# Hybrid convolution and gated-recurrence block with product-key expert feed-forward

A Trainium2 kernel in raw Bass, and a series of changes to it. Each change is traced through the code, then its result is given.

The kernel runs one sequence of 1024 tokens through a normalisation, a convolution and gated-recurrence mixer, an output projection with residual, a product-key expert layer and a final normalisation. Each phase is one or more `nc.Block()` sections in which SP, TensorE, ScalarE, VectorE and GpSimd run their own streams, many of them as `Fori` loops. Weights stream from HBM through small rings in SBUF, matmuls fill the eight banks of one `psum` tensor, and ScalarE or VectorE drain those banks into SBUF. Counting semaphores order each producer and consumer inside a block, and the block's end separates the phases. `top_experts` also counts VectorE's own steps with `step`, so that VectorE waits for its earlier results before it reads them.

## The inputs

The reference program's inputs, by name, type and shape:

~~~text
x: float32 [1, 1024, 1024]
norm_mix_g: float32 [1, 1024]
w_in: float32 [1, 1024, 3072]
conv_w: float32 [1, 31, 512]
conv_b: float32 [1, 512]
conv_norm_g: float32 [1, 512]
conv_norm_b: float32 [1, 512]
hgrn_lb_logits: float32 [2, 512]
hgrn_norm_g: float32 [1, 512]
w_out: float32 [1, 1024, 1024]
norm_ffn_g: float32 [1, 1024]
peer_w_query: float32 [1, 1024, 2048]
peer_sub_keys: float32 [1, 8, 2, 128, 128]
peer_u: float32 [1, 16384, 1024]
peer_v: float32 [1, 16384, 1024]
final_norm_g: float32 [1024]
~~~

## The kernel

This version passes the check below. Parts that the changes do not touch are left out, as marked.

~~~python
from contextlib import ExitStack
import concourse.bass as bass
from concourse import mybir
from concourse.bass import ds
P = 128
T = 1024
D = 1024
TB = T // P
KC = D // P
HALF = 512
NH = T // HALF
CG = 4
TAPS = 31
PAD = TAPS - 1
GROUP = 64
CHUNK = 64
LEVELS = 6
HEADS = 8
HP = 2 * HEADS
NK = 128
TOPK = 16
SEL = HEADS * TOPK
GT = 32
CPG = 4
GROUPS = NK // CPG
EPS = 1e-6
NEG = -3.0e38
ALU = mybir.AluOpType
ACT = mybir.ActivationFunctionType
F32 = mybir.dt.float32
BF16 = mybir.dt.bfloat16
U32 = mybir.dt.uint32
I32 = mybir.dt.int32
AX = mybir.AxisListType
PAR = {}
_at = 0
for _name, _n in (("mix_g", KC), ("ffn_g", KC), ("conv_w", CG * TAPS), ("conv_b", CG), ("conv_g", CG),
                  ("conv_nb", CG), ("hgrn_g", CG), ("lb0", CG), ("lb1", CG)):
    PAR[_name] = (_at, _at + _n)
    _at += _n
NPAR = _at
def norm_and_transpose(nc, sems, label, src, load, scaled, small, psum, ident, gain, dst, src_gate):
    loaded = [sems(f"{label}_x{t}") for t in range(TB)] if load is not None else None
    sq_done = sems(f"{label}_sq")
    ms_done = sems(f"{label}_ms")
    rms_done = sems(f"{label}_rms")
    rstd_done = sems(f"{label}_rstd")
    scaled_done = sems(f"{label}_scaled")
    tp_done = sems(f"{label}_tp")
    out_a = sems(f"{label}_out_a")
    out_v = sems(f"{label}_out_v")
    ss, ms, rms, rstd = (small[:, TB * i:TB * (i + 1)] for i in range(4))
    block = nc.Block()
    with block as blk:
        @blk.sync
        def _(sp):
            if load is not None:
                for t in range(TB):
                    sp.dma_start(src[:, t, :], load[t * P:(t + 1) * P, :]).then_inc(loaded[t], 16)
        @blk.scalar
        def _(act):
            for t in range(TB):
                if load is not None:
                    act.wait_ge(loaded[t], 16)
                act.activation(scaled[:, t, :], src[:, t, :], ACT.Square,
                               accum_out=ss[:, t:t + 1]).then_inc(sq_done, 1)
            act.wait_ge(ms_done, 1)
            act.activation(rms, ms, ACT.Sqrt).then_inc(rms_done, 1)
            for k in range(KC):
                act.wait_ge(tp_done, 2 * k + 1)
                act.activation(dst[:, k, 0:HALF], psum[:, (2 * k) % 4, :], ACT.Copy,
                               scale=gain[:, k:k + 1]).then_inc(out_a, 1)
        @blk.vector
        def _(dve):
            dve.wait_ge(sq_done, TB)
            dve.tensor_scalar(ms, ss, 1.0 / D, EPS, ALU.mult, ALU.add).then_inc(ms_done, 1)
            dve.wait_ge(rms_done, 1)
            dve.reciprocal(rstd, rms).then_inc(rstd_done, 1)
            dve.wait_ge(rstd_done, 1)
            for t in range(TB):
                dve.tensor_scalar(scaled[:, t, :], src[:, t, :], rstd[:, t:t + 1], None,
                                  ALU.mult).then_inc(scaled_done, 1)
            for k in range(KC):
                dve.wait_ge(tp_done, 2 * k + 2)
                dve.tensor_scalar(dst[:, k, HALF:T], psum[:, (2 * k + 1) % 4, :], gain[:, k:k + 1], None,
                                  ALU.mult).then_inc(out_v, 1)
        @blk.tensor
        def _(pe):
            for k in range(KC):
                for h, evacuated in ((0, out_a), (1, out_v)):
                    if k == 0:
                        pe.wait_ge(scaled_done, 4 * h + 4)
                    if k >= 2:
                        pe.wait_ge(evacuated, k - 1)
                    for j in range(4):
                        t = 4 * h + j
                        last = pe.transpose(psum[:, (2 * k + h) % 4, j * P:(j + 1) * P],
                                            scaled[:, t, k * P:(k + 1) * P], ident)
                    last.then_inc(tp_done, 1)
def hybrid_block(nc, x, const_f, const_b, const_m, params, w_stream, w_v, w_out, w_q, keys, u_t, v_t,
                 final_g, out, gates):
    top = ExitStack()
    with top:
        def sb(ctx, name, shape, dt):
            return ctx.enter_context(nc.sbuf_tensor(name, shape, dt))
        def sems(name):
            return top.enter_context(nc.semaphore(name))
        psum = top.enter_context(nc.psum_tensor("psum", [P, 8, HALF], F32))
        cf = sb(top, "cf", [P, 3 * P + TOPK], F32)
        ident, group_mean, head_mean = cf[:, 0:P], cf[:, P:2 * P], cf[:, 2 * P:3 * P]
        iota16 = cf[:, 3 * P:3 * P + TOPK]
        cb = sb(top, "cb", [P, P + T], BF16)
        iota128, restart = cb[:, 0:P], cb[:, P:P + T]
        par = sb(top, "par", [P, NPAR], F32)
        small = sb(top, "small", [P, 4 * TB], F32)
        lbs = sb(top, "lbs", [P, 8 * CG], F32)
        region_y = sb(top, "region_y", [P, 8, T], F32)
        region_x = sb(top, "region_x", [P, 8, T], F32)
        def param(name):
            return par[:, PAR[name][0]:PAR[name][1]]
        const_in = sems("const_in")
        with nc.Block() as blk:
            @blk.sync
            def _(sp):
                sp.dma_start(cf[:, :], const_f).then_inc(const_in, 16)
                sp.dma_start(cb[:, :], const_b).then_inc(const_in, 16)
                sp.dma_start(par[:, :], params).then_inc(const_in, 16)
                sp.wait_ge(const_in, 48)
        with ExitStack() as ctx:
            xin = sb(ctx, "xin", [P, TB, D], F32)
            scaled = sb(ctx, "scaled1", [P, TB, D], F32)
            norm_and_transpose(nc, sems, "n1", xin, x, scaled, small, psum, ident, param("mix_g"),
                               region_x, None)
        with ExitStack() as ctx:
            mixer(nc, ctx, sb, sems, psum, region_x, region_y, ident, group_mean, head_mean, restart, const_m,
                  param, lbs, w_stream, w_v)
        with ExitStack() as ctx:
            project_out(nc, ctx, sb, sems, psum, region_y, region_x, x, w_out)
        h_acc = region_x
        xh = region_y[:, 0:4, :].bitcast(BF16).rearrange("p a (b n) -> p (a b) n", b=2)
        xl = region_y[:, 4:8, :].bitcast(BF16).rearrange("p a (b n) -> p (a b) n", b=2)
        with ExitStack() as ctx:
            scores = sb(ctx, "scores", [P, TB, HP, NK], F32)
            with ExitStack() as inner:
                xn2 = sb(inner, "xn2", [P, KC, T], F32)
                scaled = scores[:, 0:4, :, :].rearrange("p a b n -> p (a b n)").rearrange(
                    "p (t n) -> p t n", t=TB)
                norm_and_transpose(nc, sems, "n2", h_acc, None, scaled, small, psum, ident,
                                   param("ffn_g"), xn2, None)
                queries(nc, inner, sb, sems, psum, xn2, xh, xl, w_q, keys, scores)
            with ExitStack() as inner:
                sel_t = sb(inner, "sel_t", [P, 3, T], F32)
                with ExitStack() as tk:
                    top_experts(nc, tk, sb, sems, psum, scores, ident, iota16, sel_t)
                with ExitStack() as gk:
                    dense_gates(nc, gk, sb, sems, psum, sel_t, iota128, gates)
        with ExitStack() as ctx:
            experts(nc, ctx, sb, sems, psum, xh, xl, h_acc, u_t, v_t, gates)
        with ExitStack() as ctx:
            final_norm(nc, ctx, sb, sems, h_acc, small, final_g, out)
def mixer(nc, ctx, sb, sems, psum, xn, y, ident, group_mean, head_mean, restart, const_m, param, lbs,
          w_stream, w_v):
    W_SLOTS = 2
    wr = sb(ctx, "w_ring", [P, W_SLOTS, D], F32)
    logf = sb(ctx, "logf", [P, CG, T], F32)
    key = sb(ctx, "key", [P, CG, T], F32)
    glu = sb(ctx, "glu", [P, CG, PAD + T], F32)
    qry = sb(ctx, "qry", [P, CG, T], F32)
    gte = sb(ctx, "gte", [P, CG, T], F32)
    val = sb(ctx, "val", [P, TB, HALF], F32)
    cm = sb(ctx, "cm", [P, (LEVELS + 1) * P], I32)
    wv = y[:, 4:8, :].rearrange("p a (b n) -> p (a b) n", b=2)
    lb, omlb = lbs[:, 0:CG], lbs[:, CG:2 * CG]
    tmp = [lbs[:, (2 + i) * CG:(3 + i) * CG] for i in range(6)]
    w_in = [sems(f"w_in{s}") for s in range(W_SLOTS)]
    wv_in = sems("wv_in")
    masks_in = sems("masks_in")
    proj = [sems(f"proj{b}") for b in range(4)]
    proj_out = [sems(f"proj_out{b}") for b in range(4)]
    val_mm = sems("val_mm")
    val_ok = sems("val_ok")
    pad_ok = sems("pad_ok")
    lb_step = sems("lb_step")
    lb_exp = sems("lb_exp")
    f_ok = sems("f_ok")
    ln_ok = sems("ln_ok")
    glu_ok = sems("glu_ok")
    conv = sems("conv")
    F_PAIRS, GATE_PAIRS, A_PAIRS, Q_PAIRS, G_PAIRS = (0, 2), (2, 4), (4, 6), (6, 8), (8, 10)
    with nc.Block() as blk:
        @blk.sync
        def _(sp):
            sp.dma_start(wv, w_v).then_inc(wv_in, 16)
            sp.dma_start(cm[:, :], const_m).then_inc(masks_in, 16)
            with sp.Fori(0, G_PAIRS[1]) as pair:
                for s in range(W_SLOTS):
                    sp.wait_ge(proj[2 * s + 1], pair)
                    sp.dma_start(wr[:, s, :], w_stream[ds(pair * W_SLOTS + s, 1), :, :].rearrange(
                        "a p n -> (a p) n")).then_inc(w_in[s], 16)
            sp.wait_ge(masks_in, 16)
        @blk.tensor
        def _(pe):
            def pairs(first, end):
                with pe.Fori(first, end) as pair:
                    for s in range(W_SLOTS):
                        pe.wait_ge(w_in[s], 16 * pair + 16)
                        for h in range(NH):
                            b = 2 * s + h
                            pe.wait_ge(proj_out[b], pair)
                            for k in range(KC):
                                last = pe.matmul(psum[:, b, :], wr[:, s, k * P:(k + 1) * P],
                                                 xn[:, k, h * HALF:(h + 1) * HALF],
                                                 start=(k == 0), stop=(k == KC - 1))
                            last.then_inc(proj[b], 1)
            pairs(F_PAIRS[0], A_PAIRS[1])
            pe.wait_ge(wv_in, 16)
            for t in range(TB):
                if t >= 4:
                    pe.wait_ge(val_ok, t - 3)
                for k in range(KC):
                    last = pe.matmul(psum[:, 4 + t % 4, :], xn[:, k, t * P:(t + 1) * P], wv[:, k, :],
                                     start=(k == 0), stop=(k == KC - 1))
                last.then_inc(val_mm, 1)
            pairs(Q_PAIRS[0], G_PAIRS[1])
        @blk.scalar
        def _(act):
            act.wait_ge(lb_step, 3)
            act.activation(tmp[2], tmp[1], ACT.Exp)
            act.activation(tmp[3], tmp[4], ACT.Exp).then_inc(lb_exp, 1)
            def each(pairs, base, body):
                with act.Fori(*pairs) as pair:
                    for s in range(W_SLOTS):
                        for h in range(NH):
                            b = 2 * s + h
                            act.wait_ge(proj[b], pair + 1)
                            body(psum[:, b, :], pair * W_SLOTS + (s - W_SLOTS * base), h).then_inc(proj_out[b], 1)
            def forget(ps, c, h):
                act.activation(logf[:, ds(c, 1), h * HALF:(h + 1) * HALF], ps, ACT.Sigmoid)
# ... lines 239 to 248 left out
            for t in range(TB):
                act.wait_ge(val_mm, t + 1)
                act.activation(val[:, t, :], psum[:, 4 + t % 4, :], ACT.Copy).then_inc(val_ok, 1)
            each(Q_PAIRS, Q_PAIRS[0], silu_to(qry))
            each(G_PAIRS, G_PAIRS[0], silu_to(gte))
        @blk.gpsimd
        def _(pool):
            pool.memset(glu[:, :, 0:PAD], 0.0).then_inc(pad_ok, 1)
            pool.wait_ge(lb_step, 7)
            for b in range(4):
                pool.wait_ge(proj_out[b], F_PAIRS[1])
            for c in range(CG):
                pool.tensor_scalar(logf[:, c, :], logf[:, c, :], omlb[:, c:c + 1], lb[:, c:c + 1],
                                   ALU.mult, ALU.add).then_inc(f_ok, 1)
                pool.tensor_scalar(key[:, c, :], key[:, c, :], omlb[:, c:c + 1], 1.0,
                                   ALU.mult, ALU.mult).then_inc(f_ok, 1)
        @blk.vector
        def _(dve):
            l0, l1 = param("lb0"), param("lb1")
            dve.tensor_tensor(tmp[0], l0, l1, ALU.max).then_inc(lb_step, 1)
            dve.wait_ge(lb_step, 1)
# ... lines 270 to 278 left out
            for b in range(4):
                dve.wait_ge(proj_out[b], GATE_PAIRS[1])
            with dve.Fori(*A_PAIRS) as pair:
                for s in range(W_SLOTS):
                    for h in range(NH):
                        b = 2 * s + h
                        dve.wait_ge(proj[b], pair + 1)
                        at = glu[:, ds(pair * W_SLOTS + (s - W_SLOTS * A_PAIRS[0]), 1),
                                 PAD + h * HALF:PAD + (h + 1) * HALF].rearrange("p a n -> p (a n)")
                        dve.tensor_tensor(at, at, psum[:, b, :], ALU.mult).then_inc(proj_out[b], 1)
            for c in range(CG):
                dve.wait_ge(ln_ok, c + 1)
                dve.tensor_tensor_scan(logf[:, c, :], restart, logf[:, c, :], 0.0, ALU.mult, ALU.add)
            dve.wait_ge(pad_ok, 1)
            for b in range(4):
                dve.wait_ge(proj_out[b], A_PAIRS[1])
            cw, cbias = param("conv_w"), param("conv_b")
            for c in range(CG):
                dve.tensor_scalar(y[:, c, :], glu[:, c, 0:T], cw[:, c * TAPS:c * TAPS + 1], cbias[:, c:c + 1],
# ... lines 298 to 305 left out
    def carve(n):
        flat = xn[:, :, :].rearrange("p a n -> p (a n)")
        used[0] += n
        return flat[:, used[0] - n:used[0]]
    lev = [carve(CG * P).rearrange("p (h t) -> p h t", h=CG) for _ in range(LEVELS)]
    k_end = carve(CG * P).rearrange("p (h t) -> p h t", h=CG)
    q_beg = carve(CG * P).rearrange("p (h t) -> p h t", h=CG)
# ... lines 313 to 318 left out
    LV = LEVELS
# ... lines 320 to 328 left out
    with nc.Block() as blk:
        @blk.vector
        def _(dve):
# ... lines 332 to 334 left out
            with dve.Fori(0, TB) as n:
# ... lines 336 to 359 left out
                for l in range(LV + 1):
                    dve.wait_ge(sc_mm, n * (LV + 1) + (l + 1))
                    dve.wait_ge(sc_ok, n * (LV + 1) + l)
                    dve.memset(decay[:, 0:1, 2:3], 0.0)
                    mask = cm[:, l * P:(l + 1) * P].rearrange("p (a t) -> p a t", a=1).to_broadcast([P, CG, P])
                    dve.copy_predicated(att, mask, bank(l % 2)).then_inc(sc_ok, 1)
                for c in range(2):
# ... lines 367 to 399 left out
        def _(pool):
            with pool.Fori(0, TB) as n:
                kb = key[:, :, ds(n * P, P)]
                pool.wait_ge(o_mm, 2 * n)
                pool.tensor_copy(v_blk, val[:, ds(n, 1), :].rearrange("p a (h t) -> p (a h) t", h=CG))
                pool.tensor_copy(k_blk, kb).then_inc(k_mul, 1)
                pool.wait_ge(k_mul, n * (LV + 2) + 1)
                for l in range(LV):
                    hs = CHUNK >> (l + 1)
                    pool.wait_ge(x_exp, n * (LV + 3) + (l + 1))
                    a = seg(lev[l], 2 * hs)[:, :, :, 0:hs]
                    pool.tensor_tensor(a, a, seg(k_blk, 2 * hs)[:, :, :, 0:hs], ALU.mult).then_inc(k_mul, 1)
                pool.wait_ge(x_exp, n * (LV + 3) + (LV + 1))
                pool.tensor_tensor(k_end, k_end, k_blk, ALU.mult).then_inc(k_mul, 1)
        @blk.tensor
        def _(pe):
            pe.wait_ge(init, 1)
            with pe.Fori(0, TB) as n:
# ... lines 418 to 433 left out
                for hh in range(CG):
                    last = pe.transpose(bank(2)[:, hh, :], k_end[:, hh, :], ident)
                last.then_inc(kt_mm, 1)
                pe.wait_ge(kt_ok, n + 1)
# ... lines 438 to 450 left out
                for c in range(2):
# ... lines 452 to 456 left out
                    last.then_inc(o_mm, 1)
    rt = xn[:, :, :].rearrange("p a (b n) -> p (a b) n", b=2)
    yt = y[:, :, :].rearrange("p a (b n) -> p (a b) n", b=2)
    N = 2 * 2 * CG
    CV = 2 * CG
# ... lines 462 to 464 left out
    with nc.Block() as blk:
        @blk.tensor
        def _(pe):
            with pe.Fori(0, CV // 4) as i:
                for j in range(4):
                    pe.wait_ge(mean_ok, 4 * i)
                    pe.matmul(psum[:, j, :], group_mean, yt[:, ds(4 * i + j, 1), :].rearrange("p a n -> p (a n)"),
                              start=True, stop=True).then_inc(mean_mm, 1)
            with pe.Fori(0, N // 4) as i:
                for j in range(4):
                    pe.wait_ge(sq_ok, 4 * i + j + 1)
                    pe.wait_ge(ms_ok, 4 * i)
                    sq = rt[:, ds(4 * i + j, 1), :].rearrange("p a n -> p (a n)")
                    pe.matmul(psum[:, j, :], group_mean, sq, start=True, stop=True)
                    pe.matmul(psum[:, 4 + j, :], head_mean, sq, start=True, stop=True).then_inc(ms_mm, 1)
        @blk.scalar
        def _(act):
            with act.Fori(0, N) as i:
                act.wait_ge(mean_ok, CV)
                act.activation(rt[:, ds(i, 1), :], yt[:, ds(i, 1), :], ACT.Square).then_inc(sq_ok, 1)
            with act.Fori(0, N) as i:
                act.wait_ge(ms_ok, i + 1)
                act.activation(rt[:, ds(i, 1), :], rt[:, ds(i, 1), :], ACT.Sqrt).then_inc(rt_ok, 1)
            g, b = param("conv_g"), param("conv_nb")
            for c in range(CG):
                act.wait_ge(ya_ok, 2 * c + 2)
                act.activation(y[:, c, :], y[:, c, :], ACT.Silu, scale=g[:, c:c + 1],
                               bias=b[:, c:c + 1]).then_inc(mix_done, 1)
        @blk.vector
        def _(dve):
# ... lines 495 to 509 left out
            with dve.Fori(0, N) as i:
                dve.wait_ge(rc_ok, i + 1)
                a = yt[:, ds(i, 1), :]
                dve.tensor_tensor(a, a, rt[:, ds(i, 1), :], ALU.mult).then_inc(ya_ok, 1)
            g = param("hgrn_g")
            for c in range(CG):
                dve.wait_ge(ya_ok, CV + 2 * c + 2)
# ... lines 517 to 523 left out
        def _(sp):
            sp.dma_start(wo[:, :, :], w_out.rearrange("(k p) n -> p k n", p=P)).then_inc(wo_in, 16)
            sp.dma_start(h_acc[:, :, :], x.rearrange("(t p) n -> p t n", p=P)).then_inc(x_in, 16)
        @blk.tensor
        def _(pe):
            pe.wait_ge(wo_in, 16)
            for i in range(2 * TB):
                t, h = i // 2, i % 2
                if i >= 8:
                    pe.wait_ge(h_ok, i - 7)
                for k in range(KC):
                    last = pe.matmul(psum[:, i % 8, :], y[:, k, t * P:(t + 1) * P],
                                     wo[:, k, h * HALF:(h + 1) * HALF], start=(k == 0), stop=(k == KC - 1))
                last.then_inc(o_mm, 1)
        @blk.vector
        def _(dve):
            dve.wait_ge(x_in, 16)
            for i in range(2 * TB):
                t, h = i // 2, i % 2
                dve.wait_ge(o_mm, i + 1)
                a = h_acc[:, t, h * HALF:(h + 1) * HALF]
                dve.tensor_tensor(a, a, psum[:, i % 8, :], ALU.add).then_inc(h_ok, 1)
def queries(nc, ctx, sb, sems, psum, xn2, xh, xl, w_q, keys, scores):
# ... lines 547 to 557 left out
    with nc.Block() as blk:
        @blk.sync
        def _(sp):
            sp.dma_start(kt[:, :, :], keys).then_inc(k_in, 16)
            with sp.Fori(0, HP // 2) as pair:
                for s in range(2):
                    sp.wait_ge(q_mm[2 * s + 1], pair)
                    sp.dma_start(wr[:, s, :], w_q[ds(pair * 2 + s, 1), :, :].rearrange(
                        "a p n -> (a p) n")).then_inc(w_in[s], 16)
        @blk.tensor
        def _(pe):
            pe.wait_ge(k_in, 16)
            with pe.Fori(0, HP // 2) as pair:
                for s in range(2):
                    pe.wait_ge(w_in[s], 16 * pair + 16)
                    for h in range(NH):
                        b = 2 * s + h
                        pe.wait_ge(q_ok[b], pair)
                        for k in range(KC):
                            last = pe.matmul(psum[:, b, :], wr[:, s, k * P:(k + 1) * P],
# ... lines 578 to 580 left out
                for s in range(2):
                    for h in range(NH):
                        b = 2 * s + h
                        pe.wait_ge(q_ok[b], pair + 1)
                        pe.wait_ge(s_ok[b], pair)
                        for j in range(4):
                            last = pe.matmul(psum[:, 4 + b, j * P:(j + 1) * P],
                                             qt[:, s, h * HALF + j * P:h * HALF + (j + 1) * P],
                                             kt[:, ds(2 * pair + s, 1), :].rearrange("p a n -> p (a n)"),
                                             start=True, stop=True)
                        last.then_inc(s_mm[b], 1)
        @blk.scalar
        def _(act):
            with act.Fori(0, HP // 2) as pair:
                for b in range(4):
                    act.wait_ge(q_mm[b], pair + 1)
                    act.wait_ge(s_mm[b], pair)
                    act.activation(qt[:, b // 2, (b % 2) * HALF:(b % 2 + 1) * HALF], psum[:, b, :],
                                   ACT.Copy).then_inc(q_ok[b], 1)
            for k in range(KC):
                act.activation(xh[:, k, :], xn2[:, k, :], ACT.Copy).then_inc(hi_ok, 1)
        @blk.gpsimd
        def _(pool):
            for k in range(KC):
                pool.wait_ge(hi_ok, k + 1)
                pool.tensor_tensor(xl[:, k, :], xn2[:, k, :], xh[:, k, :], ALU.subtract).then_inc(lo_ok, 1)
        @blk.vector
        def _(dve):
            with dve.Fori(0, HP // 2) as pair:
                for s in range(2):
                    for h in range(NH):
                        b = 2 * s + h
                        dve.wait_ge(s_mm[b], pair + 1)
                        dve.tensor_copy(scores[:, 4 * h:4 * h + 4, ds(2 * pair + s, 1), :].rearrange(
                            "p t a n -> p t (a n)"),
                            psum[:, 4 + b, :].rearrange("p (t n) -> p t n", t=4)).then_inc(s_ok[b], 1)
def top_experts(nc, ctx, sb, sems, psum, scores, ident, iota16, sel_t):
    sc = sb(ctx, "tk_sc", [P, HP, NK], F32)
    rest = sb(ctx, "tk_rest", [P, HP, NK], F32)
    best = sb(ctx, "tk_best", [P, HP, TOPK], F32)
    bidx = sb(ctx, "tk_bidx", [P, HP, TOPK], U32)
    bidf = sb(ctx, "tk_bidf", [P, HP, TOPK], F32)
    cand = sb(ctx, "tk_cand", [P, HEADS, TOPK * TOPK], F32)
    crest = sb(ctx, "tk_crest", [P, HEADS, TOPK * TOPK], F32)
    tops = sb(ctx, "tk_tops", [P, HEADS, TOPK], F32)
    ci = sb(ctx, "tk_ci", [P, HEADS, TOPK], U32)
    cab = sb(ctx, "tk_cab", [P, 2, SEL], U32)
    cabf = sb(ctx, "tk_cabf", [P, 2, SEL], F32)
    hit = sb(ctx, "tk_hit", [P, 2, SEL, TOPK], F32)
    sel = sb(ctx, "tk_sel", [P, 3, SEL], F32)
    ex = sb(ctx, "tk_ex", [P, HEADS, TOPK], F32)
    es = sb(ctx, "tk_es", [P, 2, HEADS], F32)
    sc_in, step, e_ok = sems("tk_in"), sems("tk_step"), sems("tk_e_ok")
    picked, found = sems("tk_picked"), sems("tk_found")
    tp, tp_ok = sems("tk_tp"), sems("tk_tp_ok")
    spare = sb(ctx, "tk_spare", [P, 2], F32)
    STEPS = 16
    EXP_IN = 12
    with nc.Block() as blk:
        @blk.scalar
        def _(act):
            with act.Fori(0, TB) as n:
                act.wait_ge(step, STEPS * n + 0)
                act.activation(sc[:, :, :], scores[:, ds(n, 1), :, :].rearrange("p a h n -> p (a h) n"),
                               ACT.Copy).then_inc(sc_in, 1)
                act.wait_ge(step, STEPS * n + EXP_IN)
                act.activation(ex[:, :, :], ex[:, :, :], ACT.Exp).then_inc(e_ok, 1)
                act.wait_ge(tp, n + 1)
                act.activation(sel_t[:, :, ds(n * P, P)], psum[:, 0, 0:3 * P].rearrange("p (a t) -> p a t", a=3),
                               ACT.Copy).then_inc(tp_ok, 1)
        @blk.vector
        def _(dve):
            with dve.Fori(0, TB) as n:
                done = [0]
                def then(ins):
                    done[0] += 1
                    ins.then_inc(step, 1)
                    dve.wait_ge(step, STEPS * n + done[0])
                    dve.memset(spare[:, 0:1], 0.0)
                dve.wait_ge(sc_in, n + 1)
                dve.memset(spare[:, 1:2], 0.0)
                for h in range(HP):
                    last = dve.max(best[:, h, 0:8], sc[:, h, :])
                then(last)
                for h in range(HP):
                    dve.match_replace(rest[:, h, :], best[:, h, 0:8], sc[:, h, :], NEG)
                    last = dve.max_index(bidx[:, h, 0:8], best[:, h, 0:8], sc[:, h, :])
                then(last)
                for h in range(HP):
                    last = dve.max(best[:, h, 8:16], rest[:, h, :])
                then(last)
                for h in range(HP):
                    last = dve.max_index(bidx[:, h, 8:16], best[:, h, 8:16], rest[:, h, :])
                then(last)
                two = best[:, :, :].rearrange("p (h a) k -> p h a k", a=2)
                a = two[:, :, 0:1, :].rearrange("p h a k -> p h k a").to_broadcast([P, HEADS, TOPK, TOPK])
                b = two[:, :, 1:2, :].to_broadcast([P, HEADS, TOPK, TOPK])
                dve.tensor_copy(bidf[:, :, :], bidx[:, :, :])
# ... lines 679 to 686 left out
                for h in range(HEADS):
                    last = dve.max(tops[:, h, 8:16], crest[:, h, :])
                then(last)
                for h in range(HEADS):
                    last = dve.max_index(ci[:, h, 8:16], tops[:, h, 8:16], crest[:, h, :])
                then(last)
                cflat = ci[:, :, :].rearrange("p h k -> p (h k)")
                dve.tensor_scalar(cab[:, 0, :], cflat, 4, None, ALU.logical_shift_right)
                then(dve.tensor_scalar(cab[:, 1, :], cflat, TOPK - 1, None, ALU.bitwise_and))
                then(dve.tensor_copy(cabf[:, :, :], cab[:, :, :]))
                for i in range(2):
                    rank = cabf[:, i, :].rearrange("p (k a) -> p k a", a=1).to_broadcast([P, SEL, TOPK])
                    last = dve.tensor_tensor(hit[:, i, :, :], rank, iota16.rearrange(
                        "p (a k) -> p a k", a=1).to_broadcast([P, SEL, TOPK]), ALU.is_equal)
                last.then_inc(picked, 1)
                then(dve.tensor_tensor(ex[:, :, :], tops[:, :, :],
                                       tops[:, :, 0:1].to_broadcast([P, HEADS, TOPK]), ALU.subtract))
                assert done[0] == EXP_IN
                dve.wait_ge(e_ok, n + 1)
                then(dve.reduce_sum(es[:, 0, :], ex[:, :, :], AX.X))
                then(dve.reciprocal(es[:, 1, :], es[:, 0, :]))
                dve.wait_ge(tp, n)
                then(dve.tensor_tensor(sel[:, 2, :].rearrange("p (h k) -> p h k", h=HEADS), ex[:, :, :],
                                       es[:, 1, :].rearrange("p (h a) -> p h a", a=1).to_broadcast(
                                           [P, HEADS, TOPK]), ALU.mult))
                dve.wait_ge(found, n + 1)
                then(dve.reduce_sum(sel[:, 0:2, :], hit[:, :, :, :], AX.X))
                assert done[0] == STEPS
        @blk.gpsimd
        def _(pool):
            with pool.Fori(0, TB) as n:
                pool.wait_ge(picked, n + 1)
                for i in range(2):
                    for h in range(HEADS):
                        idx = bidf[:, 2 * h + i:2 * h + i + 1, :].to_broadcast([P, TOPK, TOPK])
                        a = hit[:, i, h * TOPK:(h + 1) * TOPK, :]
                        last = pool.tensor_tensor(a, a, idx, ALU.mult)
                last.then_inc(found, 1)
        @blk.tensor
        def _(pe):
            with pe.Fori(0, TB) as n:
                pe.wait_ge(step, STEPS * n + STEPS)
                pe.wait_ge(tp_ok, n)
                for i in range(3):
                    last = pe.transpose(psum[:, 0, i * P:(i + 1) * P], sel[:, i, :], ident)
                last.then_inc(tp, 1)
def dense_gates(nc, ctx, sb, sems, psum, sel_t, iota128, gates):
    RING = 2
    NB = 4
    hot = sb(ctx, "hot", [P, RING, 4, 3, P], BF16)
    glo = sb(ctx, "glo", [P, T], F32)
    ghi = sb(ctx, "ghi", [P, T], BF16)
    tile = sb(ctx, "g_tile", [P, 2, NK, GT], F32)
    Q = GT // 4
    pre, hot_ok, g_mm, g_ok = sems("g_pre"), sems("hot_ok"), sems("g_mm"), sems("g_ok")
    g_st = [sems(f"g_st{i}") for i in range(2)]
    with nc.Block() as blk:
        @blk.vector
        def _(dve):
            dve.tensor_copy(ghi[:, :], sel_t[:, 2, :]).then_inc(pre, 1)
            dve.wait_ge(pre, 1)
            dve.tensor_tensor(glo[:, :], sel_t[:, 2, :], ghi[:, :], ALU.subtract).then_inc(pre, 1)
            dve.wait_ge(pre, 2)
            with dve.Fori(0, T // (4 * RING)) as i:
                for r in range(RING):
                    dve.wait_ge(g_mm, RING * i)
                    for j in range(4):
                        t = i * (4 * RING) + (4 * r + j)
                        i1 = sel_t[:, 0, ds(t, 1)]
                        i2 = sel_t[:, 1, ds(t, 1)]
                        dve.tensor_scalar(hot[:, r, j, 0, :], iota128, i1, None, ALU.is_equal)
                        dve.tensor_scalar(hot[:, r, j, 1, :], iota128, i2, sel_t[:, 2, ds(t, 1)],
                                          ALU.is_equal, ALU.mult)
                        last = dve.tensor_scalar(hot[:, r, j, 2, :], iota128, i2, glo[:, ds(t, 1)],
                                                 ALU.is_equal, ALU.mult)
                    last.then_inc(hot_ok, 1)
        @blk.tensor
        def _(pe):
            with pe.Fori(0, T // (4 * NB)) as i:
                for b in range(NB):
                    pe.wait_ge(hot_ok, NB * i + b + 1)
                    pe.wait_ge(g_ok, NB * i)
                    r = b % RING
                    for j in range(4):
                        for part in (1, 2):
                            last = pe.matmul(psum[:, b, j * P:(j + 1) * P], hot[:, r, j, 0, :],
                                             hot[:, r, j, part, :], start=(part == 1), stop=(part == 2))
                    last.then_inc(g_mm, 1)
        @blk.scalar
        def _(act):
            with act.Fori(0, T // (2 * GT)) as i:
                for u in range(2):
                    act.wait_ge(g_st[u], 16 * i)
                    for q in range(Q):
                        b = q % NB
                        act.wait_ge(g_mm, 2 * Q * i + u * Q + q + 1)
                        act.activation(tile[:, u, :, 4 * q:4 * q + 4].rearrange("p c t -> p t c"),
                                       psum[:, b, :].rearrange("p (t c) -> p t c", t=4),
                                       ACT.Copy).then_inc(g_ok, 1)
        @blk.sync
        def _(sp):
            with sp.Fori(0, T // (2 * GT)) as i:
                for u in range(2):
                    sp.wait_ge(g_ok, 2 * Q * i + (u + 1) * Q)
                    sp.dma_start(gates[ds(2 * i + u, 1), :, :].rearrange("a p n -> (a p) n"),
                                 tile[:, u, :, :].rearrange("p c t -> p (c t)")).then_inc(g_st[u], 16)
            for u in range(2):
                sp.wait_ge(g_st[u], 16 * T // (2 * GT))
def experts(nc, ctx, sb, sems, psum, xh, xl, h_acc, u_t, v_t, gates):
# ... lines 796 to 805 left out
    AB = 4
    U = 2 * CPG
    O = 2 * TB
# ... lines 809 to 814 left out
    FREE_STAGE, FREE_GE, FREE_W, FREE_Y, FREE_BANK = 2, 4, U, O, 4
    def slots(eng, slot):
        slot(0, 0)
        with eng.Fori(0, GROUPS // 2 - 1) as i:
            slot(2 * i + 1, 1)
            slot(2 * i + 2, 0)
# ... lines 821 to 825 left out
    with nc.Block() as blk:
# ... lines 827 to 888 left out
        def _(act):
            def split(stage, high, arrived, done, g, c):
                act.wait_ge(arrived[c % 2], g * (8 * CPG) + (16 * (c // 2) + 16))
                act.activation(high, stage[:, c % 2, :], ACT.Copy).then_inc(done, 1)
            def slot(g, par):
                for c in range(CPG):
# ... lines 895 to 911 left out
        def _(pool):
            def low(stage, high, lo, highs, done, g, c):
                pool.wait_ge(highs, g * CPG + (c + 1))
                pool.tensor_tensor(lo, stage[:, c % 2, :], high, ALU.subtract).then_inc(done, 1)
            def slot(g, par):
                for c in range(CPG):
                    for h in range(NH):
                        k = 2 * c + h
                        pool.wait_ge(a_hi, g * U + (k + 1))
                        pool.tensor_tensor(wl[:, par, c, h * HALF:(h + 1) * HALF], ge[:, k % 4, :],
                                           wh[:, par, c, h * HALF:(h + 1) * HALF],
                                           ALU.subtract).then_inc(a_lo, 1)
                    low(vf, vh[:, par, c, :], vl[:, par, c, :], v_hi, v_lo, g, c)
                    if not is_last(g):
                        low(uf, uh[:, c, :], ul[:, c, :], u_hi, u_lo, g + 1, c)
            pool.engine_nop().then_inc(u_lo, FREE_STAGE)
            pool.engine_nop().then_inc(v_lo, FREE_STAGE)
            pool.engine_nop().then_inc(a_lo, FREE_GE)
            for c in range(CPG):
                low(uf, uh[:, c, :], ul[:, c, :], u_hi, u_lo, 0, c)
            slots(pool, slot)
        @blk.vector
        def _(dve):
# ... lines 935 to 949 left out
            def slot(g, par):
                weigh(g, par)
                if not is_first(g):
                    add(g - 1)
            dve.engine_nop().then_inc(a_ge, FREE_GE)
            dve.engine_nop().then_inc(a_w, FREE_W)
            dve.engine_nop().then_inc(y_ok, FREE_BANK)
            slots(dve, slot)
            add(GROUPS - 1)
# ... lines 959 to 967 left out
        def _(sp):
            sp.dma_start(fg[:, :], final_g).then_inc(g_in, 16)
            for t in range(TB):
                sp.wait_ge(o_ok, t + 1)
                sp.dma_start(out[t * P:(t + 1) * P, :], sq[:, t, :]).then_inc(stored, 16)
            sp.wait_ge(stored, 16 * TB)
        @blk.scalar
        def _(act):
            for t in range(TB):
                act.activation(sq[:, t, :], h_acc[:, t, :], ACT.Square, accum_out=ss[:, t:t + 1]).then_inc(sq_ok, 1)
            act.wait_ge(ms_ok, 1)
            act.activation(rms, ms, ACT.Sqrt).then_inc(rms_ok, 1)
        @blk.vector
        def _(dve):
            dve.wait_ge(sq_ok, TB)
            dve.tensor_scalar(ms, ss, 1.0 / D, EPS, ALU.mult, ALU.add).then_inc(ms_ok, 1)
            dve.wait_ge(rms_ok, 1)
            dve.reciprocal(rstd, rms).then_inc(rs_ok, 1)
            dve.wait_ge(rs_ok, 1)
            dve.wait_ge(g_in, 16)
            for t in range(TB):
                dve.scalar_tensor_tensor(out=sq[:, t, :], in0=h_acc[:, t, :], scalar=rstd[:, t:t + 1],
                                         in1=fg[:, :], op0=ALU.mult, op1=ALU.mult).then_inc(o_ok, 1)
def _layout(i):
    import numpy as np
    import ml_dtypes
    f = np.float32
    c = np.ascontiguousarray
    eye = np.eye(P, dtype=f)
    groups = np.kron(np.eye(P // GROUP, dtype=f), np.full((GROUP, GROUP), 1.0 / GROUP, f))
    heads = np.full((P, P), 1.0 / P, f)
    iota16 = np.broadcast_to(np.arange(TOPK, dtype=f), (P, TOPK))
    restart = np.ones((P, T), f)
    restart[:, ::CHUNK] = 0.0
    iota = np.broadcast_to(np.arange(P, dtype=f), (P, P))
    s, t = np.arange(P)[:, None], np.arange(P)[None, :]
    masks = []
    for level in range(LEVELS):
        n = CHUNK >> level
        masks.append((s // n == t // n) & (s % n < n // 2) & (t % n >= n // 2))
    masks.append(s == t)
    cols = lambda v, n: np.asarray(v, f).reshape(n, P).T
    w_in = np.asarray(i["w_in"])[0].reshape(KC, P, 6, CG, P)
    stream = w_in[:, :, [3, 1, 0, 2, 5]].transpose(2, 3, 1, 0, 4).reshape(5 * CG, P, D)
    w_v = w_in[:, :, 4].reshape(KC, P, HALF).transpose(1, 0, 2)
    conv_w = np.asarray(i["conv_w"])[0].T.reshape(CG, P, TAPS).transpose(1, 0, 2).reshape(P, CG * TAPS)
    params = np.concatenate([
        cols(i["norm_mix_g"], KC), cols(i["norm_ffn_g"], KC), conv_w, cols(i["conv_b"], CG),
        cols(i["conv_norm_g"], CG), cols(i["conv_norm_b"], CG), cols(i["hgrn_norm_g"], CG),
        cols(np.asarray(i["hgrn_lb_logits"])[0], CG), cols(np.asarray(i["hgrn_lb_logits"])[1], CG)], axis=1)
    return {
        "x": c(np.asarray(i["x"]).reshape(T, D)),
        "const_f": c(np.concatenate([eye, groups, heads, iota16], axis=1)),
        "const_b": c(np.concatenate([iota, restart], axis=1).astype(ml_dtypes.bfloat16)),
        "const_m": c(np.concatenate(masks, axis=1).astype(np.int32)),
        "params": c(params),
        "w_stream": c(stream),
        "w_v": c(w_v),
        "w_out": c(np.asarray(i["w_out"])[0]),
        "w_q": c(np.asarray(i["peer_w_query"])[0].reshape(KC, P, HP, P).transpose(2, 1, 0, 3).reshape(HP, P, D)),
        "keys": c(np.asarray(i["peer_sub_keys"])[0].reshape(HP, NK, P).transpose(2, 0, 1)),
        "u_t": c(np.asarray(i["peer_u"])[0].reshape(NK, NK, KC, P).transpose(1, 3, 2, 0).reshape(NK, P, D)),
        "v_t": c(np.asarray(i["peer_v"])[0].reshape(NK, NK, D).transpose(1, 0, 2)),
        "final_g": c(np.broadcast_to(np.asarray(i["final_norm_g"]), (P, D))),
    }
def kernel(**inputs):
    import numpy as np
    import concourse.bacc as bacc
    from concourse.bass_utils import run_bass_kernel_spmd as run
    nc = bacc.Bacc("TRN2", target_bir_lowering=False, num_devices=1)
    arrays = {f"in_{n}_dram": a for n, a in _layout(inputs).items()}
    args = [nc.dram_tensor(n, a.shape, mybir.dt.from_np(a.dtype), kind="ExternalInput").ap()
            for n, a in arrays.items()]
    args.append(nc.dram_tensor("out_0_dram", (T, D), F32, kind="ExternalOutput").ap())
    args.append(nc.dram_tensor("gates_dram", (T // GT, P, NK * GT), F32, kind="Internal").ap())
    hybrid_block(nc, *args)
    r = run(nc, [arrays], core_ids=[0])
    return np.asarray(r.results[0]["out_0_dram"]).reshape(1, T, D)
~~~

## The check

Each version is built for the chip and then run in the instruction-level simulator with its race detector on. The run must end, and the outputs must be finite and agree with the reference within bounds. A version can fail by a data race (a PSUM bank conflict among them), a semaphore race, a deadlock, NaN or inf, wrong values, a read of memory that it has not written, or a refusal by the build. The simulator fills memory that was never written with NaN and refuses most reads of bytes that still belong to an earlier tile.

## Change 1, to the kernel above

~~~diff
--- before.py
+++ after.py
@@ -24,6 +24,7 @@
 CPG = 4
 GROUPS = NK // CPG
 EPS = 1e-6
+BASE = 1
 NEG = -3.0e38
 ALU = mybir.AluOpType
 ACT = mybir.ActivationFunctionType
@@ -39,6 +40,9 @@
     PAR[_name] = (_at, _at + _n)
     _at += _n
 NPAR = _at
+def begin(eng, counters):
+    for c in counters:
+        eng.sem_inc(c, BASE)
 def norm_and_transpose(nc, sems, label, src, load, scaled, small, psum, ident, gain, dst, src_gate):
     loaded = [sems(f"{label}_x{t}") for t in range(TB)] if load is not None else None
     sq_done = sems(f"{label}_sq")
@@ -194,19 +198,20 @@
             sp.dma_start(cm[:, :], const_m).then_inc(masks_in, 16)
             with sp.Fori(0, G_PAIRS[1]) as pair:
                 for s in range(W_SLOTS):
-                    sp.wait_ge(proj[2 * s + 1], pair)
+                    sp.wait_ge(proj[2 * s + 1], BASE + pair)
                     sp.dma_start(wr[:, s, :], w_stream[ds(pair * W_SLOTS + s, 1), :, :].rearrange(
                         "a p n -> (a p) n")).then_inc(w_in[s], 16)
             sp.wait_ge(masks_in, 16)
         @blk.tensor
         def _(pe):
+            begin(pe, [*proj, val_mm])
             def pairs(first, end):
                 with pe.Fori(first, end) as pair:
                     for s in range(W_SLOTS):
                         pe.wait_ge(w_in[s], 16 * pair + 16)
                         for h in range(NH):
                             b = 2 * s + h
-                            pe.wait_ge(proj_out[b], pair)
+                            pe.wait_ge(proj_out[b], BASE + pair)
                             for k in range(KC):
                                 last = pe.matmul(psum[:, b, :], wr[:, s, k * P:(k + 1) * P],
                                                  xn[:, k, h * HALF:(h + 1) * HALF],
@@ -216,7 +221,7 @@
             pe.wait_ge(wv_in, 16)
             for t in range(TB):
                 if t >= 4:
-                    pe.wait_ge(val_ok, t - 3)
+                    pe.wait_ge(val_ok, BASE + t - 3)
                 for k in range(KC):
                     last = pe.matmul(psum[:, 4 + t % 4, :], xn[:, k, t * P:(t + 1) * P], wv[:, k, :],
                                      start=(k == 0), stop=(k == KC - 1))
~~~

The change adds `BASE = 1`, has TensorE raise `proj` and `val_mm` by it in `mixer`, and adds it to the waits on `proj[2 * s + 1]`, `proj_out` and `val_ok`. Two things are to be checked: whether each ScalarE and VectorE wait on `proj` or `val_mm` passes only after the matmuls it guards, and whether `proj_out` and `val_ok` count from the base that TensorE's waits assume.

`begin(pe, [*proj, val_mm])` sets five counters to 1 before any matmul of `mixer`. ScalarE still waits `act.wait_ge(proj[b], pair + 1)` and `act.wait_ge(val_mm, t + 1)`, and VectorE still waits for `pair + 1`. After n groups a counter stands at n + 1, so every such wait passes one group early. In banks 0 to 3 this yields wrong data from written memory, because the transposes of the first `norm_and_transpose` filled those banks.

`proj_out` and `val_ok` start at 0. TensorE's pair 0 asks for 1, and the early drain of pair 0 supplies it; pair 9 asks for 10, and ten drains supply that. The streams therefore move on, one group out of step.

That leads to `val`. At t = 0 ScalarE asks `val_mm` for 1, which has stood there since the start, and copies bank 4. The earlier transposes used only banks taken `% 4`. TensorE reaches bank 4 only after `pairs(F_PAIRS[0], A_PAIRS[1])`, whose pairs 4 and 5 VectorE drains. ScalarE reads a PSUM bank that nothing has written.

Verdict: it reads memory that it has not written, or goes out of bounds.

Result: the version read memory that it had not written, or went out of bounds.

~~~text
RuntimeError: Attempt to read data for psum tensor psum (id: 1) accessed memory that's uninitialized
~~~

## Change 2, to the kernel above

~~~diff
--- before.py
+++ after.py
@@ -30,7 +30,7 @@
 F32 = mybir.dt.float32
 BF16 = mybir.dt.bfloat16
 U32 = mybir.dt.uint32
-I32 = mybir.dt.int32
+U8 = mybir.dt.uint8
 AX = mybir.AxisListType
 PAR = {}
 _at = 0
@@ -111,6 +111,7 @@
         iota16 = cf[:, 3 * P:3 * P + TOPK]
         cb = sb(top, "cb", [P, P + T], BF16)
         iota128, restart = cb[:, 0:P], cb[:, P:P + T]
+        cm = sb(top, "cm", [P, (LEVELS + 1) * P], U8)
         par = sb(top, "par", [P, NPAR], F32)
         small = sb(top, "small", [P, 4 * TB], F32)
         lbs = sb(top, "lbs", [P, 8 * CG], F32)
@@ -124,15 +125,16 @@
             def _(sp):
                 sp.dma_start(cf[:, :], const_f).then_inc(const_in, 16)
                 sp.dma_start(cb[:, :], const_b).then_inc(const_in, 16)
+                sp.dma_start(cm[:, :], const_m).then_inc(const_in, 16)
                 sp.dma_start(par[:, :], params).then_inc(const_in, 16)
-                sp.wait_ge(const_in, 48)
+                sp.wait_ge(const_in, 64)
         with ExitStack() as ctx:
             xin = sb(ctx, "xin", [P, TB, D], F32)
             scaled = sb(ctx, "scaled1", [P, TB, D], F32)
             norm_and_transpose(nc, sems, "n1", xin, x, scaled, small, psum, ident, param("mix_g"),
                                region_x, None)
         with ExitStack() as ctx:
-            mixer(nc, ctx, sb, sems, psum, region_x, region_y, ident, group_mean, head_mean, restart, const_m,
+            mixer(nc, ctx, sb, sems, psum, region_x, region_y, ident, group_mean, head_mean, restart, cm,
                   param, lbs, w_stream, w_v)
         with ExitStack() as ctx:
             project_out(nc, ctx, sb, sems, psum, region_y, region_x, x, w_out)
@@ -158,7 +160,7 @@
             experts(nc, ctx, sb, sems, psum, xh, xl, h_acc, u_t, v_t, gates)
         with ExitStack() as ctx:
             final_norm(nc, ctx, sb, sems, h_acc, small, final_g, out)
-def mixer(nc, ctx, sb, sems, psum, xn, y, ident, group_mean, head_mean, restart, const_m, param, lbs,
+def mixer(nc, ctx, sb, sems, psum, xn, y, ident, group_mean, head_mean, restart, cm, param, lbs,
           w_stream, w_v):
     W_SLOTS = 2
     wr = sb(ctx, "w_ring", [P, W_SLOTS, D], F32)
@@ -168,13 +170,11 @@
     qry = sb(ctx, "qry", [P, CG, T], F32)
     gte = sb(ctx, "gte", [P, CG, T], F32)
     val = sb(ctx, "val", [P, TB, HALF], F32)
-    cm = sb(ctx, "cm", [P, (LEVELS + 1) * P], I32)
     wv = y[:, 4:8, :].rearrange("p a (b n) -> p (a b) n", b=2)
     lb, omlb = lbs[:, 0:CG], lbs[:, CG:2 * CG]
     tmp = [lbs[:, (2 + i) * CG:(3 + i) * CG] for i in range(6)]
     w_in = [sems(f"w_in{s}") for s in range(W_SLOTS)]
     wv_in = sems("wv_in")
-    masks_in = sems("masks_in")
     proj = [sems(f"proj{b}") for b in range(4)]
     proj_out = [sems(f"proj_out{b}") for b in range(4)]
     val_mm = sems("val_mm")
@@ -191,13 +191,11 @@
         @blk.sync
         def _(sp):
             sp.dma_start(wv, w_v).then_inc(wv_in, 16)
-            sp.dma_start(cm[:, :], const_m).then_inc(masks_in, 16)
             with sp.Fori(0, G_PAIRS[1]) as pair:
                 for s in range(W_SLOTS):
                     sp.wait_ge(proj[2 * s + 1], pair)
                     sp.dma_start(wr[:, s, :], w_stream[ds(pair * W_SLOTS + s, 1), :, :].rearrange(
                         "a p n -> (a p) n")).then_inc(w_in[s], 16)
-            sp.wait_ge(masks_in, 16)
         @blk.tensor
         def _(pe):
             def pairs(first, end):
@@ -1019,7 +1017,7 @@
         "x": c(np.asarray(i["x"]).reshape(T, D)),
         "const_f": c(np.concatenate([eye, groups, heads, iota16], axis=1)),
         "const_b": c(np.concatenate([iota, restart], axis=1).astype(ml_dtypes.bfloat16)),
-        "const_m": c(np.concatenate(masks, axis=1).astype(np.int32)),
+        "const_m": c(np.concatenate(masks, axis=1).astype(np.uint8)),
         "params": c(params),
         "w_stream": c(stream),
         "w_v": c(w_v),
~~~

The change stores the masks as uint8 instead of int32, moves `cm` from `mixer` to the top scope, and loads it with the constants under `const_in` in place of `masks_in`. Two things are to be checked: whether `copy_predicated` accepts a broadcast uint8 `mask` and selects the same elements, and whether the `const_in` wait of 64 orders the `cm` load before every read of it.

`mask` is `cm[:, l * P:(l + 1) * P]` with l from 0 to 6, seven blocks of 128 that fill the 896 columns exactly. `to_broadcast([P, CG, P])` repeats a block over four heads with unit step inside it. A uint8 element is one byte and may start at any address. The masks are numpy booleans, so `astype(np.uint8)` gives the same 0 and 1 as before. The mask elements are still exactly 0 and 1, so `copy_predicated` selects the same elements. `mybir.dt.from_np` makes the DRAM tensor uint8 too, equal to `cm`'s `U8`, so the load from SP needs no cast, which the Trainium skill's page "DMA: Bandwidth & Descriptors" allows only from GpSimd.

Four DMAs now each raise `const_in` by 16, and 4 × 16 = 64. The count reaches 64 only when every increment of all four has arrived, the load of `cm` included. `sp.wait_ge(const_in, 64)` ends SP's stream in the first block, and that block closes only when its streams have ended. Every read of `cm` lies in a later block of `mixer`. `cm` belongs to `top`, so its bytes stay reserved until then.

Verdict: it passes the check.

Result: the version passed the check.

## Change 3, on top of change 2

~~~diff
--- before.py
+++ after.py
@@ -628,12 +628,10 @@
     sel = sb(ctx, "tk_sel", [P, 3, SEL], F32)
     ex = sb(ctx, "tk_ex", [P, HEADS, TOPK], F32)
     es = sb(ctx, "tk_es", [P, 2, HEADS], F32)
-    sc_in, step, e_ok = sems("tk_in"), sems("tk_step"), sems("tk_e_ok")
+    sc_in, step, e_in, e_ok = sems("tk_in"), sems("tk_step"), sems("tk_e_in"), sems("tk_e_ok")
     picked, found = sems("tk_picked"), sems("tk_found")
-    tp, tp_ok = sems("tk_tp"), sems("tk_tp_ok")
-    spare = sb(ctx, "tk_spare", [P, 2], F32)
+    sel_ok, tp, tp_ok = sems("tk_sel_ok"), sems("tk_tp"), sems("tk_tp_ok")
     STEPS = 16
-    EXP_IN = 12
     with nc.Block() as blk:
         @blk.scalar
         def _(act):
@@ -641,7 +639,7 @@
                 act.wait_ge(step, STEPS * n + 0)
                 act.activation(sc[:, :, :], scores[:, ds(n, 1), :, :].rearrange("p a h n -> p (a h) n"),
                                ACT.Copy).then_inc(sc_in, 1)
-                act.wait_ge(step, STEPS * n + EXP_IN)
+                act.wait_ge(e_in, n + 1)
                 act.activation(ex[:, :, :], ex[:, :, :], ACT.Exp).then_inc(e_ok, 1)
                 act.wait_ge(tp, n + 1)
                 act.activation(sel_t[:, :, ds(n * P, P)], psum[:, 0, 0:3 * P].rearrange("p (a t) -> p a t", a=3),
@@ -654,9 +652,7 @@
                     done[0] += 1
                     ins.then_inc(step, 1)
                     dve.wait_ge(step, STEPS * n + done[0])
-                    dve.memset(spare[:, 0:1], 0.0)
                 dve.wait_ge(sc_in, n + 1)
-                dve.memset(spare[:, 1:2], 0.0)
                 for h in range(HP):
                     last = dve.max(best[:, h, 0:8], sc[:, h, :])
                 then(last)
@@ -699,7 +695,7 @@
                 last.then_inc(picked, 1)
                 then(dve.tensor_tensor(ex[:, :, :], tops[:, :, :],
                                        tops[:, :, 0:1].to_broadcast([P, HEADS, TOPK]), ALU.subtract))
-                assert done[0] == EXP_IN
+                dve.engine_nop().then_inc(e_in, 1)
                 dve.wait_ge(e_ok, n + 1)
                 then(dve.reduce_sum(es[:, 0, :], ex[:, :, :], AX.X))
                 then(dve.reciprocal(es[:, 1, :], es[:, 0, :]))
@@ -709,6 +705,7 @@
                                            [P, HEADS, TOPK]), ALU.mult))
                 dve.wait_ge(found, n + 1)
                 then(dve.reduce_sum(sel[:, 0:2, :], hit[:, :, :, :], AX.X))
+                dve.engine_nop().then_inc(sel_ok, 1)
                 assert done[0] == STEPS
         @blk.gpsimd
         def _(pool):
@@ -723,7 +720,7 @@
         @blk.tensor
         def _(pe):
             with pe.Fori(0, TB) as n:
-                pe.wait_ge(step, STEPS * n + STEPS)
+                pe.wait_ge(sel_ok, n + 1)
                 pe.wait_ge(tp_ok, n)
                 for i in range(3):
                     last = pe.transpose(psum[:, 0, i * P:(i + 1) * P], sel[:, i, :], ident)
~~~

The change removes `spare` and its memsets from `top_experts`, and signals ScalarE and TensorE through `e_in` and `sel_ok`, raised by `engine_nop`, instead of `step`. Two things are to be checked: whether every part of each `max`, `match_replace` and `max_index` following a wait is held by that wait, and whether `e_in` and `sel_ok` rise only after `ex` and `sel` are written.

`then` now ends with `dve.wait_ge(step, STEPS * n + done[0])`, and the next search instruction follows that wait directly in VectorE's stream. `match_replace` and `max_index` each become two engine instructions, a load of the match values and the search itself. VectorE's queue is strict FIFO by the Trainium skill's page "PSUM — Partial Sum Buffer". Both parts therefore stand behind the wait: the load that reads `best` or `tops`, and the search that reads `sc`, `rest`, `cand` or `crest`. `dve.wait_ge(sc_in, n + 1)` holds the first `max` over `sc` by the same queue order.

After the subtraction into `ex` come four more calls of `then`, and `assert done[0] == STEPS` fixes the last at 16, so `ex` is step 12. VectorE waits for `step` to reach 16n + 12 before the `engine_nop` that raises `e_in`. `sel[:, 2, :]` is step 15 and `sel[:, 0:2, :]` step 16, and the wait for 16n + 16 precedes the nop on `sel_ok`. Each nop runs once per trip, so ScalarE and TensorE, asking for n + 1, start after completed writes.

Verdict: it passes the check.

Result: the version passed the check.

## Change 4, on top of change 2

~~~diff
--- before.py
+++ after.py
@@ -631,7 +631,7 @@
     sc_in, step, e_ok = sems("tk_in"), sems("tk_step"), sems("tk_e_ok")
     picked, found = sems("tk_picked"), sems("tk_found")
     tp, tp_ok = sems("tk_tp"), sems("tk_tp_ok")
-    spare = sb(ctx, "tk_spare", [P, 2], F32)
+    spare = sb(ctx, "tk_spare", [P, 1], F32)
     STEPS = 16
     EXP_IN = 12
     with nc.Block() as blk:
@@ -654,9 +654,9 @@
                     done[0] += 1
                     ins.then_inc(step, 1)
                     dve.wait_ge(step, STEPS * n + done[0])
-                    dve.memset(spare[:, 0:1], 0.0)
+                    dve.memset(spare[:, :], 0.0)
                 dve.wait_ge(sc_in, n + 1)
-                dve.memset(spare[:, 1:2], 0.0)
+                dve.memset(spare[:, :], 0.0)
                 for h in range(HP):
                     last = dve.max(best[:, h, 0:8], sc[:, h, :])
                 then(last)
~~~

The change narrows `spare` in `top_experts` from two columns to one, so that the memset in `then` and the one after the `sc_in` wait write the same column. Two things are to be checked: whether the last memset of one `Fori` iteration is ordered before the memset following the next `sc_in` wait, and whether successive `spare` memsets within an iteration are ordered through `step`.

An iteration's last call is `then(dve.reduce_sum(sel[:, 0:2, :], ...))`: the reduction raises `step` to 16n + 16, VectorE waits for that, and a memset of `spare[:, :]` follows with no increment. The next iteration opens with `dve.wait_ge(sc_in, n + 1)`, with n now one higher, and a second memset of `spare[:, :]`. ScalarE raises `sc_in` after `act.wait_ge(step, STEPS * n + 0)`, which the reduction satisfies. The chain covers VectorE's work through the reduction and stops one instruction short of the closing memset. From the second trip on, two writes of the same column of `tk_spare` have no semaphore between them, which is a data race.

Inside one iteration each memset but the closing one is followed by work whose last instruction raises `step`, and the next memset stands behind the wait on that count. The memset after `sc_in` is covered by step 1 in the same way, so these pairs are ordered.

Both writes store 0.0 in a column that no printed line reads, so either order leaves the same value; the race detector's rule is what breaks.

Verdict: it fails with a data race.

Result: the version failed with a data race.

~~~text
RaceCondition: Single-core race (core 0)
WRITE(tk_spare) without proper synchronization with prior op WRITE(tk_spare) which is DVE instruction #870, but this WRITE is only synchronized with DVE instructions through #869.
Prior Instruction I-2666 : DVE Memset wait:S[tk_step]>=R[DVE_tmp_2663] out=[dt.float32@tk_spare_set:[[1, 128], [1, 1]]] mode=Const constant=0 
Current Instruction I-2465 : DVE Memset wait:S[tk_in]>=R[DVE_tmp_2462] out=[dt.float32@tk_spare_set:[[1, 128], [1, 1]]] mode=Const constant=0 
~~~
